# A change to a kernel

A Trainium2 kernel in raw Bass. Each change is traced through the code before it is run; then its result is given, and at the end why.

## The inputs

From the reference program:

~~~python
D_MODEL = 1024
BATCH = 1
SEQ = 1024
DEPTH = 1
GRID_W = 64
CTX_LEN = 256
HEAD_DIM = 64
A_HEADS = 8
A_KV_HEADS = 2
A_WINDOW = 128
A_BLOCK = 128
B_HEADS = 8
NA_MAX_KH = 8
NA_KW = 16
NA_ROW_BLOCK = 2
A_WIDTH = A_HEADS * HEAD_DIM
A_KV_WIDTH = A_KV_HEADS * HEAD_DIM
B_WIDTH = B_HEADS * HEAD_DIM
MIX_WIDTH = A_WIDTH + B_WIDTH
IN_COLS = A_WIDTH + 2 * A_KV_WIDTH + 3 * B_WIDTH
FFN_HIDDEN = -(-8 * D_MODEL // (3 * 256)) * 256
N_MOD = 6
ROPE_BASE = 10000.0
EPS = 1e-6
CHUNK = 64
D_MIX = D_MODEL
D_A = D_MIX // 2
D_B = D_MIX - D_A
A_HEADS_2 = 4
A_HEAD_DIM = D_A // A_HEADS_2
B_HEADS_2 = 4
B_DK = D_B // 2
B_DV = D_B
B_HEAD_K = B_DK // B_HEADS_2
B_HEAD_V = B_DV // B_HEADS_2
B_GATE_RANK = 16
B_GATE_TAU = 16.0
D_FF = 4 * D_MODEL
D_IN = 2 * D_A + 2 * B_DK + 2 * B_DV + B_GATE_RANK
_drawn_inputs = setup_inputs
def setup_inputs(seed=0):
    out = dict(first_inputs(seed))
    for name, value in second_inputs(seed + 1).items():
        if name != "x":
            out[name + "_2"] = value
    return out
def setup_inputs(seed=0):
    import zlib
    import numpy as np
    out = dict(_drawn_inputs(seed))
    spreads = {}
    factors = {'norm1_g': 4.218,
     'qn_a': 8.0,
     'kn_a': 8.0,
     'sink_a': 8.0,
     'qn_b': 8.0,
     'kn_b': 8.0,
     'rpb_b': 8.0,
     'on_a': 3.521,
     'on_b': 3.519,
     'norm2_g': 2.826,
     'gmlp_ln_g_2': 19.262,
     'gmlp_ln_b_2': 45.446,
     'gla_out_g_2': 10.122,
     'gmlp_bs_2': 8.0,
     'gmlp_out_g_2': 6.361,
     'post_mix_g_2': 2.957,
     'pre_ff_g_2': 2.773,
     'post_ff_g_2': 3.1}
    for name, (base, spread) in spreads.items():
        noise = np.random.default_rng([zlib.crc32(name.encode()), seed]).standard_normal(out[name].shape)
        drawn = base * np.exp(spread * noise) if base else spread * noise
        out[name] = __import__('jax').numpy.asarray(drawn.astype(out[name].dtype))
    for name, factor in factors.items():
        out[name] = (out[name] * factor).astype(out[name].dtype)
    return out
~~~

## The kernel

This version passes the check below. Parts that the changes do not touch are left out, as marked.

~~~python
from contextlib import ExitStack
import numpy as np
import concourse.bass as bass
from concourse import mybir
F32 = mybir.dt.float32
F32R = mybir.dt.float32r
ALU = mybir.AluOpType
ACT = mybir.ActivationFunctionType
AX_X = mybir.AxisListType.X
ds = bass.ds
P = 128
D = 1024
S = 1024
# ... lines 14 to 38 left out
def program(nc, t, out):
# ... lines 40 to 130 left out
    with ctx:
# ... lines 132 to 219 left out
        def norm_tile(pool, j, before, width, groups=1):
# ... lines 221 to 244 left out
        def turned(b, bank0=4, step=2):
            return ps[:, bank0 + step * b:bank0 + step * b + 2, :].rearrange("p a (k n) -> p (a k) n", n=P)
        def turn_tile(pe, j, b, before, bank0=4, step=2):
# ... lines 248 to 256 left out
        def turned_hi(act, j, b, before, bank0=4, at=0, step=2):
            act.wait_ge(tr_done, before + 1)
            act.wait_ge(tr_done, before + j + 1)
            act.activation(tile_cols(ht_hi, j + at), turned(b, bank0, step), ACT.Copy).then_inc(th_done, 1)
        def turned_lo(dve, j, b, before, bank0=4, at=0, step=2):
            dve.wait_ge(th_done, before + j + 1)
            dve.tensor_tensor(tile_cols(ht_lo, j + at), turned(b, bank0, step), tile_cols(ht_hi, j + at).bitcast(F32), ALU.subtract).then_inc(tl_done, 1)
        def norms_pool(pool, n, before, width, groups=1, shift=None, shifts=0):
# ... lines 265 to 275 left out
        def turn_act(act, n, before, used, at=0):
# ... lines 277 to 281 left out
        def turn_dve(dve, n, before, source, gain, shifted=False, at=0):
# ... lines 283 to 305 left out
        def split_lo(dve, p, slot):
            dve.wait_ge(w_hi_done, p + 1)
            dve.tensor_tensor(w_lo[:, slot, :], staged(p)[:, :], w_hi[:, slot, :].bitcast(F32), ALU.subtract).then_inc(w_lo_done, 1)
# ... lines 309 to 378 left out
        def heads_dve(dve, panel, before, p_next, tiles, t0, d0, sq0, n, mods=None):
# ... lines 380 to 483 left out
        def keys_dve(dve):
            dve_q(dve, 0, 0, 0)
            for j in range(10):
                dve.wait_ge(kt_hi, j + 1)
                dve.tensor_tensor(kt[:, :, 1, j * P:(j + 1) * P], turned_keys(j), kt[:, :, 0, j * P:(j + 1) * P].bitcast(F32),
                                  ALU.subtract).then_inc(kt_lo, 1)
# ... lines 490 to 732 left out
        def dve_q(dve, ph, i, n):
            dve.wait_ge(qh_done, quad(ph, i, n) + 1)
            dve.tensor_tensor(q_t[:, n // 4, 1, :], ps[:, 6, :], q_t[:, n // 4, 0, :].bitcast(F32), ALU.subtract).then_inc(ql_done, 1)
# ... lines 736 to 861 left out
        def quarter_dve(dve, q):
# ... lines 863 to 866 left out
            low = dve.tensor_tensor(quarter(out_lo0, q), quarter(out_raw, q), quarter(out_hi0, q).bitcast(F32), ALU.subtract)
# ... lines 868 to 1064 left out
        P1, P2, P6, P5, P7, P3, P4 = range(7)
        FIRST = (P1, P2, P3, P5, P7, P6, P4)
        DOWN = ("P1", "P5", "P6", "P3", "P7", "P2", "P4")
# ... lines 1068 to 1072 left out
        def seven(tag, n, kinds, w_up, w_down, rows_at, t_at, act_at, s_at, side_at, tiny_at, first=None):
# ... lines 1074 to 1077 left out
            if first is None:
                names = ("sq", "ms", "rs", "scaled", "rows", "mixed", "turned", "hi7", "lo7", "w_sum", "w_hi", "w_lo", "made", "kept",
                         "joined", "silu_done", "acted", "act_sum", "sum_stored", "t_sum", "a2_hi", "a2_lo", "w2_hi", "w2_lo",
                         "step_done", "bank_done", "y_copy", "y_add")
                (f.sq, f.ms, f.rs, f.scaled, f.rows, f.mixed, f.turned, f.hi7, f.lo7, f.w_sum, f.w_hi, f.w_lo, f.made, f.kept,
# ... lines 1083 to 1088 left out
                (f0.sq, f0.ms, f0.rs, f0.scaled, f0.rows, f0.mixed, f0.turned, f0.hi7, f0.lo7, f0.w_sum, f0.w_hi, f0.w_lo, f0.made, f0.kept,
# ... lines 1090 to 1092 left out
            else:
                (f.sq, f.ms, f.rs, f.scaled, f.rows, f.mixed, f.turned, f.hi7, f.lo7, f.w_sum, f.w_hi, f.w_lo, f.made, f.kept,
                 f.joined, f.silu_done, f.acted, f.act_sum, f.sum_stored, f.t_sum, f.a2_hi, f.a2_lo, f.w2_hi, f.w2_lo,
                 f.step_done, f.bank_done, f.y_copy, f.y_add) = (
                     first.sq, first.ms, first.rs, first.scaled, first.rows, first.mixed, first.turned, first.hi7, first.lo7, first.w_sum,
# ... lines 1098 to 1103 left out
                f0.mixed, f0.turned, f0.hi7, f0.lo7 = 16, 24, 24, 24
# ... lines 1105 to 1126 left out
            def x_of(part, b, k):
                if b in (P1, P2):
                    return (ht_hi, ht_lo)[part][:, (4 if b == P2 else 0) + k, 0:512]
                if b in (P5, P3):
                    return (ht_hi, ht_lo)[part][:, (4 if b == P3 else 0) + k, 512:1024]
                return (t_hi, t_lo)[part][(P6, P7, P4).index(b)][:, k, :]
            def late_block(part, g, j):
                cols = slice(j * P, (j + 1) * P)
                high = slice(512 + j * P, 512 + (j + 1) * P)
                if g == 0:
                    return (ht_hi, ht_lo)[part][:, 4:8, high]
                if g == 1:
                    return (ht_hi, ht_lo)[part][:, 0:4, high]
                return (t_hi, t_lo)[part][(3, 2, 4).index(g)][:, :, cols]
            def late_at(e):
                return 4 + (e % 4 if e < 12 else (e - 12) % 3)
            def bank_late(e):
                return ps[:, late_at(e), :].rearrange("p (k n) -> p k n", n=P)
            def place_of(q, b):
                return 7 * q + (FIRST.index(b) if q == 0 else b)
            def w_at(q, b):
                return {P6: P3, P3: P6}.get(b, b) if q == 0 else b
            def half(j, k):
                return rows[:, j, 512 * k:512 * (k + 1)]
            f.row = lambda j: rows[:, j, :]
            def square_row(act, j, source):
                if j:
                    act.wait_ge(f.sq, f0.sq + j)
                act.activation(junk[:, :], source, ACT.Square, accum_out=sq_sum[:, j:j + 1]).then_inc(f.sq, 1)
            def root_row(pool, j):
                pool.wait_ge(f.sq, f0.sq + j + 1)
                pool.tensor_scalar(sq_ms[:, j:j + 1], sq_sum[:, j:j + 1], 1.0 / D, EPS, ALU.mult, ALU.add).then_inc(f.ms, 1)
                pool.wait_ge(f.ms, f0.ms + j + 1)
                pool.tensor_tensor(sq_rs[:, j:j + 1], sq_ms[:, j:j + 1], neg_half[:, 0:1], ALU.pow).then_inc(f.rs, 1)
            def turn_row(pe, j):
                pe.wait_ge(f.rows, f0.rows + j + 1)
                if j >= 2:
                    pe.wait_ge(f.lo7, f0.lo7 + j - 1)
                for k in range(KT):
                    mm = pe.transpose(ps[:, 4 + 2 * (j % 2) + k // 4, (k % 4) * P:(k % 4 + 1) * P],
                                      rows[:, j, k * P:(k + 1) * P], ident[:, :])
                mm.then_inc(f.turned, 1)
            def turn_block(pe, g, j):
                e = 4 * g + j
                if g == 0:
                    pe.wait_ge(f.rows, f0.rows + 4 + j + 1)
                else:
                    pe.wait_ge(f.mixed, f0.mixed + (2 * j + 1, 2 * j + 2, 8 + j + 1, 12 + j + 1)[g - 1])
                held = [x for x in range(e) if late_at(x) == late_at(e)]
                pe.wait_ge(f.lo7, f0.lo7 + (3 + j // 2 if g == 0 else 4 + held[-1] + 1))
                source = (half(4 + j, 1), half(j, 0), half(4 + j, 0), half(4 + j, 1), half(j, 1))[g]
                for k in range(4):
                    mm = pe.transpose(ps[:, late_at(e), k * P:(k + 1) * P], source[:, k * P:(k + 1) * P], ident[:, :])
                mm.then_inc(f.turned, 1)
            def row_hi(act, j):
                act.wait_ge(f.turned, f0.turned + j + 1)
                act.activation(tile_cols(ht_hi, j), turned(j % 2), ACT.Copy).then_inc(f.hi7, 1)
            def row_lo(dve, j):
                dve.wait_ge(f.hi7, f0.hi7 + j + 1)
                dve.tensor_tensor(tile_cols(ht_lo, j), turned(j % 2), tile_cols(ht_hi, j).bitcast(F32), ALU.subtract).then_inc(f.lo7, 1)
            def block_hi(act, g, j):
                act.wait_ge(f.turned, f0.turned + 4 + 4 * g + j + 1)
                act.activation(late_block(0, g, j), bank_late(4 * g + j), ACT.Copy).then_inc(f.hi7, 1)
            def block_lo(dve, g, j):
                dve.wait_ge(f.hi7, f0.hi7 + 4 + 4 * g + j + 1)
                dve.tensor_tensor(late_block(1, g, j), bank_late(4 * g + j), late_block(0, g, j).bitcast(F32), ALU.subtract).then_inc(f.lo7, 1)
            def mix_first(dve, j):
                a, c, d = half(j, 0), half(4 + j, 0), half(4 + j, 1)
                dve.wait_ge(f.turned, f0.turned + j + 1)
                dve.wait_ge(f.rows, f0.rows + 4 + j + 1)
# ... lines 1197 to 1211 stand in the diff
                c, kind = q // per, q % per
                if q >= 2:
                    sp.wait_ge(f.w_lo, f0.w_lo + 7 * (q - 1))
                sp.dma_start(slot(q)[:, :, :], panel_of(t[w_up[kind]], c * PN)).then_inc(f.w_in[q % 2], 16)
            def w_block(q, K, part):
                return slot(q)[:, 4 * K:4 * K + 4, part * P:(part + 1) * P]
            def w_source(q, b):
                return (w_block(q, 0, 0), w_block(q, 1, 0), w_s2[:, :, :], w_s1[:, :, :], w_block(q, 0, 1), w_block(q, 1, 0),
                        w_block(q, 1, 1))[b]
            def weight_hi(act, q, b):
                if b in (P6, P5, P7, P3):
                    act.wait_ge(f.w_sum, f0.w_sum + 4 * q + {P6: 2, P5: 1, P7: 3, P3: 4}[b])
                else:
                    act.wait_ge(f.w_in[q % 2], f0.w_in[q % 2] + 16 * (q // 2 + 1))
                if q:
                    act.wait_ge(f.made, f0.made + place_of(q - 1, {P6: P3, P3: P6}.get(b, b) if q == 1 else b) + 1)
                act.activation(w7_hi[w_at(q, b)][:, :, :], w_source(q, b), ACT.Copy).then_inc(f.w_hi, 1)
            def weight_lo(dve, q, b):
                dve.wait_ge(f.w_hi, f0.w_hi + place_of(q, b) + 1)
                dve.tensor_tensor(w7_lo[w_at(q, b)][:, :, :], w_source(q, b), w7_hi[w_at(q, b)][:, :, :].bitcast(F32), ALU.subtract).then_inc(f.w_lo, 1)
            def weight_sum(dve, q, i):
                a11, a12, a21, a22 = w_block(q, 0, 0), w_block(q, 1, 0), w_block(q, 0, 1), w_block(q, 1, 1)
                if i == 0:
                    dve.wait_ge(f.w_in[q % 2], f0.w_in[q % 2] + 16 * (q // 2 + 1))
                    if q:
                        dve.wait_ge(f.w_lo, f0.w_lo + 7 * (q - 1) + (6 if q == 1 else 4))
                    out, x, y, op = w_s1[:, :, :], a21, a22, ALU.add
                elif i == 1:
                    dve.wait_ge(f.w_sum, f0.w_sum + 4 * q + 1)
                    out, x, y, op = w_s2[:, :, :], w_s1[:, :, :], a11, ALU.subtract
                elif i == 2:
                    dve.wait_ge(f.w_sum, f0.w_sum + 4 * q + 1)
                    out, x, y, op = a21, a11, a21, ALU.subtract
                else:
                    dve.wait_ge(f.w_sum, f0.w_sum + 4 * q + 2)
                    dve.wait_ge(f.w_lo, f0.w_lo + 7 * q + 2)
                    out, x, y, op = a12, a12, w_s2[:, :, :], ALU.subtract
                dve.tensor_tensor(out, x, y, op).then_inc(f.w_sum, 1)
            def bank(q, b):
                if q == 0:
                    return ps[:, (0, 1, 7, 3, 0, 2, 4)[b], :]
                return ps[:, (7 * q + b) % 4, :]
            JOINED = {P2: 1, P6: 2, P5: 5, P7: 4, P3: 6, P4: 7}
            def product(pe, q, b):
                pe.wait_ge(f.w_lo, f0.w_lo + place_of(q, b) + 1)
                if q == 0:
                    pe.wait_ge(f.lo7, f0.lo7 + {P1: 4, P2: 4, P3: 8, P5: 12, P7: 16, P6: 20, P4: 24}[b])
                    if b == P7:
                        pe.wait_ge(f.kept, f0.kept + 1)
                elif q == 1 and b < 4:
                    pe.wait_ge(f.joined, f0.joined + JOINED[(P5, P7, P2, P3)[b]])
                else:
                    before, held = (7 * q + b - 4) // 7, (7 * q + b - 4) % 7
                    if held == P1:
                        pe.wait_ge(f.kept, f0.kept + before + 1)
                    else:
                        pe.wait_ge(f.joined, f0.joined + 7 * before + JOINED[held])
                for k in range(4):
                    pe.matmul(bank(q, b), w7_hi[w_at(q, b)][:, k, :], x_of(0, b, k), start=(k == 0), stop=False)
                    pe.matmul(bank(q, b), w7_hi[w_at(q, b)][:, k, :], x_of(1, b, k), start=False, stop=False)
                    mm = pe.matmul(bank(q, b), w7_lo[w_at(q, b)][:, k, :], x_of(0, b, k), start=False, stop=(k == 3))
                mm.then_inc(f.made, 1)
            def parts(q):
                c = q // per
                c11, c21, c22, c12 = (((gate if gated and q % 2 == 0 else acts[c % len(acts)]))[:, x, :] for x in range(4))
                return c11, c21, c22, c12
            def keep(act, q):
                act.wait_ge(f.made, f0.made + place_of(q, P1) + 1)
                if q:
                    act.wait_ge(f.joined, f0.joined + 7 * (q - 1) + 2)
                act.activation(c1[:, :], bank(q, P1), ACT.Copy).then_inc(f.kept, 1)
            def join(dve, q, i):
                c11, c21, c22, c12 = parts(q)
                done = f0.joined + 7 * q
                made = (P2, P6, P5, P7, P7, P3, P4)[i]
                dve.wait_ge(f.made, f0.made + place_of(q, made) + 1)
                if i == 0:
                    c = q // per
                    dve.wait_ge(f.kept, f0.kept + q + 1)
                    if q == 0:
                        dve.wait_ge(f.turned, f0.turned + 24)
# ... lines 1293 to 1300 left out
                out, x, b = ((c11, c1[:, :], P2), (c21, c1[:, :], P6), (c12, c21, P5), (c21, c21, P7), (c22, c21, P5), (c12, c12, P3),
                             (c21, c21, P4))[i]
# ... lines 1303 to 1320 left out
            def sum_of(dve, c, i):
# ... lines 1322 to 1327 left out
                x, y, op = ((c12, c22, ALU.add), (sums[:, 0, :], c11, ALU.subtract), (c11, c12, ALU.subtract),
                            (c21, sums[:, 1, :], ALU.subtract))[i]
# ... lines 1330 to 1348 left out
            def tick_act(act, q, b):
                if b == P1:
                    keep(act, q)
                if q + 1 < Q:
                    weight_hi(act, q + 1, b)
                elif b == P3:
                    step_act(act, 0)
                elif b == P4:
                    step_act(act, 1)
                    step_act(act, 2)
                for i in {P6: (0,), P3: (1,), P4: (2, 3)}.get(b, ()):
# ... lines 1360 to 1363 left out
            def tick_dve(dve, q, b):
                for i in {P2: (0,), P6: (1,), P5: (2,), P7: (3, 4), P3: (5,), P4: (6,)}.get(b, ()):
                    join(dve, q, i)
                if q + 1 < Q:
                    weight_lo(dve, q + 1, b)
                    if b in (P1, P2, P6, P5):
                        weight_sum(dve, q + 1, {P1: 0, P2: 1, P6: 2, P5: 3}[b])
                elif b == P3:
                    step_dve(dve, 0)
                elif b == P4:
                    step_dve(dve, 1)
                    step_dve(dve, 2)
                if gated and q % 2:
                    for i in {P2: (0,), P7: (1,), P3: (2,), P4: (3,)}.get(b, ()):
# ... lines 1378 to 1380 left out
                if q == Q - 1 and b == P4:
# ... lines 1382 to 1392 left out
            free_at = (P2 + 1, P5 + 1, P3 + 1, P4 + 1)
# ... lines 1394 to 1446 left out
            def t_sum(dve, s):
                i, c = s // n, s % n
                if i in (1, 2, 4, 5):
# ... lines 1450 to 1455 left out
                    dve.tensor_tensor(dst[:, :], x[:, :], y[:, :], ALU.subtract).then_inc(f.t_sum, 1)
            def step_dve(dve, s):
# ... lines 1458 to 1461 left out
                dve.tensor_tensor(a_lo[r][:, :], a_raw[s % LOOK][:, :], a_hi[r][:, :].bitcast(F32), ALU.subtract).then_inc(f.a2_lo, 1)
                dve.wait_ge(f.w2_hi, f0.w2_hi + s + 1)
                dve.tensor_tensor(b_lo[r][:, :], b_source(s)[:, :], b_hi[r][:, :].bitcast(F32), ALU.subtract).then_inc(f.w2_lo, 1)
                if s // n == 5:
                    t_sum(dve, s)
            def down_bank(i, j):
                return ps[:, (4 if DOWN[i] in ("P1", "P6", "P7", "P4") else 0) + j, :]
# ... lines 1469 to 1515 left out
                    if i == 2:
                        dve.wait_ge(f.y_copy, f0.y_copy + 4 + j + 1)
                        dve.tensor_tensor(y21, y11, down_bank(i, j), ALU.add).then_inc(f.y_add, 1)
                        dve.wait_ge(f.y_add, f0.y_add + 2 * j + 1)
                        dve.tensor_tensor(y12, y21, y22, ALU.add).then_inc(f.y_add, 1)
                    elif i == 3:
                        dve.wait_ge(f.y_add, f0.y_add + 2 * j + 2)
                        dve.tensor_tensor(y12, y12, down_bank(i, j), ALU.add).then_inc(f.y_add, 1)
                    elif i == 4:
                        dve.wait_ge(f.y_add, f0.y_add + 2 * j + 2)
                        dve.tensor_tensor(y21, y21, down_bank(i, j), ALU.add).then_inc(f.y_add, 1)
                        dve.wait_ge(f.y_add, f0.y_add + 12 + 2 * j + 1)
                        dve.tensor_tensor(y22, y22, y21, ALU.add).then_inc(f.y_add, 1)
                    else:
                        dve.wait_ge(f.y_add, f0.y_add + 2 * j + 1)
                        dve.tensor_tensor(y11, y11, down_bank(i, j), ALU.add).then_inc(f.y_add, 1)
            def down_sp(sp, beside):
                for s in range(LOOK, 7 * n):
                    step_sp(sp, s)
                    beside(sp, s)
            def down_pe(pe):
                for s in range(7 * n - TAIL):
                    step_pe(pe, s)
            def down_act(act, beside):
                for s in range(3, 7 * n):
                    step_act(act, s)
                    if s % n == 2 and s // n in (1, 2):
                        copies_act(act, s // n - 1)
                    beside(act, s)
            def down_dve(dve, beside):
                for s in range(3, 7 * n):
                    step_dve(dve, s)
                    if s % n == 2 and s // n in (3, 4, 5, 6):
                        adds_dve(dve, s // n - 1)
                    beside(dve, s)
            f.square_row, f.root_row = square_row, root_row
            f.turn_row, f.turn_block, f.row_hi, f.row_lo, f.block_hi, f.block_lo = turn_row, turn_block, row_hi, row_lo, block_hi, block_lo
            f.mix_first, f.mix_second, f.mix_third = mix_first, mix_second, mix_third
            f.load, f.weight_hi, f.weight_lo, f.weight_sum, f.product = load, weight_hi, weight_lo, weight_sum, product
            f.up_sp, f.tick_act, f.tick_dve, f.Q = up_sp, tick_act, tick_dve, Q
            f.down_sp, f.down_pe, f.down_act, f.down_dve, f.tail_pe, f.down_bank = down_sp, down_pe, down_act, down_dve, tail_pe, down_bank
            return f
        def blocks_pe(pe, f, evac):
            pe.wait_ge(dense_evac, evac - 3)
            f.product(pe, 0, P1)
            f.turn_block(pe, 0, 0)
            f.turn_block(pe, 0, 1)
            pe.wait_ge(dense_evac, evac - 2)
            f.product(pe, 0, P2)
            f.turn_block(pe, 0, 2)
            f.turn_block(pe, 0, 3)
            for j in range(3):
                f.turn_block(pe, 1, j)
            pe.wait_ge(dense_evac, evac)
            f.product(pe, 0, P3)
            f.turn_block(pe, 1, 3)
            for j in range(3):
                f.turn_block(pe, 2, j)
            f.product(pe, 0, P5)
            f.turn_block(pe, 2, 3)
            for j in range(3):
                f.turn_block(pe, 3, j)
            f.product(pe, 0, P7)
            f.turn_block(pe, 3, 3)
            f.turn_block(pe, 4, 0)
            f.turn_block(pe, 4, 1)
            f.product(pe, 0, P6)
            f.turn_block(pe, 4, 2)
            f.turn_block(pe, 4, 3)
            f.product(pe, 0, P4)
# ... lines 1586 to 1601 stand in the diff
                    f.block_hi(act, g, j)
            for b in (P6, P5, P7, P3, P4):
                f.tick_act(act, 0, b)
            for q in range(1, f.Q):
                for b in range(7):
                    f.tick_act(act, q, b)
        def blocks_dve(dve, f):
            f.mix_first(dve, 2)
            for j in range(4):
                f.block_lo(dve, 0, j)
            f.mix_first(dve, 3)
            for j in range(4):
                f.block_lo(dve, 1, j)
# ... lines 1615 to 1638 stand in the diff
        f1 = seven("swiglu", CH1, "gu", ("w_gate", "w_up"), "w_down", k_off, (nat, nat + 16384, k_off + 32768),
                   (k_off + 8192, k_off), k_off + 16384, units(ht, 14, 24, 26, 28, 30), head_gain_at)
        def first_weights_act(act, f, before, behind):
            act.wait_ge(dense_done, before)
            for b in (P1, P2, P3, P5):
                f.weight_hi(act, 0, b)
        def first_weights_dve(dve, f):
            for i in range(3):
                f.weight_sum(dve, 0, i)
            f.weight_lo(dve, 0, P1)
            f.weight_lo(dve, 0, P2)
            f.weight_sum(dve, 0, 3)
            f.weight_lo(dve, 0, P3)
            f.weight_lo(dve, 0, P5)
        OUT_COL = [0, 1, 2, 3, 1, 0]
        OUT_PART = [(0, 0), (1, 0), (2, 0), (3, 0), (2, 4), (3, 4), (4, 4), (5, 4)]
        OUT_STAGE = [out_raw, stage, stage_x, stage, stage, stage_x]
        OUT_LANDED = {1: weights_landed(P_O + 1), 2: (w_landed_2, 64), 3: weights_landed(P_O + 3), 4: weights_landed(P_O + 4),
                      5: (w_landed_2, 80)}
        OUT_FREE = {3: D_O + 8, 4: D_O + 20, 5: D_O + 24}
        OUT_END = D_O + 32
        def out_w(x):
            return (out_hi0[:, :], out_lo0[:, :]) if x == 0 else (w_hi[:, x % 2, :], w_lo[:, x % 2, :])
        def out_load(sp, x):
            sp.dma_start(OUT_STAGE[x][:, :].rearrange("p (k n) -> p k n", k=KT),
                         panel_of(t["w_out"], OUT_COL[x] * PN)).then_inc(OUT_LANDED[x][0], 16)
        def out_split_hi(act, x):
            act.wait_ge(*OUT_LANDED[x])
            if x in OUT_FREE:
                act.wait_ge(dense_done, OUT_FREE[x])
            act.activation(out_w(x)[0], OUT_STAGE[x][:, :], ACT.Copy).then_inc(w_hi_done, 1)
        def out_split_lo(dve, x):
            dve.wait_ge(w_hi_done, P_O + x + 1)
            dve.tensor_tensor(out_w(x)[1], OUT_STAGE[x][:, :], out_w(x)[0].bitcast(F32), ALU.subtract).then_inc(w_lo_done, 1)
        def out_bank(h, i):
            return ps[:, 4 + i if h < 2 else i, 0:PN]
        def out_tile(pe, h, i):
            x, first = OUT_PART[h]
            if i == 0:
                pe.wait_ge(w_lo_done, P_O + x + 1)
            if h == 2:
                pe.wait_ge(tl_done, T_O + NT)
            else:
                pe.wait_ge(tl_done, T_O + first + i + 1)
                pe.wait_ge(dense_evac, D_O + 4 * h + i + 1 - 4)
            wh, wl = (w.rearrange("p (k n) -> p k n", k=KT) for w in out_w(x))
            for k in range(KT):
                a, b = (s[:, k, (first + i) * P:(first + i + 1) * P] for s in (ht_hi, ht_lo))
                pe.matmul(out_bank(h, i), a, wh[:, k, :], start=(k == 0), stop=False)
                pe.matmul(out_bank(h, i), a, wl[:, k, :], start=False, stop=False)
                mm = pe.matmul(out_bank(h, i), b, wh[:, k, :], start=False, stop=(k == KT - 1))
            mm.then_inc(dense_done, 1)
        def merge_sp(sp):
            def x_row(j):
                sp.wait_ge(xn_done, T_O + j + 1)
                sp.dma_start(q_nat[:, j, :], t["x"][0, j * P:(j + 1) * P, :]).then_inc(x_in[j], 16)
            def x1_row(j):
                sp.wait_ge(merged, (12 if j < 4 else 24) + j + 1)
                sp.dma_start(x1_dram[j * P:(j + 1) * P, :], q_nat[:, j, :]).then_inc(x1_stored, 16)
            sp.dma_start(mod_2[:, 0, :], mod_dram[0].partition_broadcast(P)).then_inc(g1_in, 16)
            out_load(sp, 1)
            for j in range(4):
                x_row(j)
            out_load(sp, 2)
            sp.wait_ge(w_lo_done, P_O + 2)
            out_load(sp, 3)
            for j in range(1, 3):
                sp.dma_start(mod_2[:, j, :], mod_dram[j].partition_broadcast(P)).then_inc(mod2_in, 16)
            sp.wait_ge(tr_done, T_O + NT)
            sp.dma_start(norm2[:, :], t["norm2_g"][0].partition_broadcast(P)).then_inc(norm2_in, 16)
            for j in range(4, NT):
                x_row(j)
            sp.wait_ge(w_lo_done, P_O + 4)
            out_load(sp, 5)
            out_load(sp, 4)
            for j in range(4):
                x1_row(j)
            sp.wait_ge(w_lo_done, P_O + 5)
            f1.load(sp, 0)
            sp.wait_ge(w_lo_done, P_O + 6)
            f1.load(sp, 1)
            for j in range(4, NT):
                x1_row(j)
        def merge_pool(pool):
# ... lines 1723 to 1728 stand in the diff
            for h in range(8):
                for i in range(4):
                    out_tile(pe, h, i)
                    if (h, i) in OUT_TURN:
                        out_turn(pe, OUT_TURN[h, i])
                    if (h, i) in OUT_ROW:
                        f1.turn_row(pe, OUT_ROW[h, i])
            blocks_pe(pe, f1, OUT_END)
        def merge_act(act):
            def square(j):
                act.wait_ge(merged, (12 if j < 4 else 24) + j + 1)
                f1.square_row(act, j, q_nat[:, j, :])
            def row(j):
                act.wait_ge(dense_done, D_O + 16)
                f1.row_hi(act, j)
            out_hi(act, 1)
            sum_b(act, NT - 1)
            out_hi(act, 2)
            out_split_hi(act, 1)
            out_hi(act, 3)
            out_hi(act, 4)
            out_hi(act, 5)
            out_split_hi(act, 2)
            out_hi(act, 6)
            out_hi(act, 7)
            out_split_hi(act, 3)
            for j in range(4):
                square(j)
            row(0)
            out_split_hi(act, 4)
            row(1)
            row(2)
            out_split_hi(act, 5)
            row(3)
            act.wait_ge(dense_done, D_O + 28)
            for b in (P1, P2, P3, P5):
                f1.weight_hi(act, 0, b)
                if b == P2:
                    square(4)
            for j in range(5, NT):
                square(j)
            act.wait_ge(dense_done, OUT_END)
            act.wait_ge(x1_stored, 16 * NT)
            blocks_act(act, f1)
        def merge_dve(dve):
            def merge(h, i):
                x, first = OUT_PART[h]
                n, j = 4 * h + i, first + i
                cols = slice(OUT_COL[x] * PN, (OUT_COL[x] + 1) * PN)
                dve.wait_ge(dense_done, D_O + n + 1)
                if n == 0:
                    dve.wait_ge(g1_in, 16)
                if n >= 2:
                    dve.wait_ge(merged, n - 1)
                dve.tensor_tensor(tmp[:, n % 2, :], out_bank(h, i), mod_2[:, 0, cols], ALU.mult).then_inc(dense_evac, 1)
                dve.wait_ge(dense_evac, D_O + n + 1)
                if h in (0, 4):
                    dve.wait_ge(x_in[j], 32)
                dve.tensor_tensor(q_nat[:, j, cols], q_nat[:, j, cols], tmp[:, n % 2, :], ALU.add).then_inc(merged, 1)
            def modulate(k):
                if k == 0:
                    dve.wait_ge(gain2_done, 1)
                    dve.wait_ge(tr_done, T_O + NT)
                    dve.wait_ge(dense_done, D_O + 4)
                dve.wait_ge(f1.rs, k + 1)
                dve.wait_ge(merged, (12 if k < 4 else 24) + k + 1)
                dve.scalar_tensor_tensor(out=f1.row(k), in0=q_nat[:, k, :], scalar=f1.roots[:, k:k + 1], in1=mod_2[:, 2, :],
                                         op0=ALU.mult, op1=ALU.mult).then_inc(f1.scaled, 1)
                dve.wait_ge(f1.scaled, k + 1)
# ... lines 1798 to 1936 left out
        def swiglu_dve(dve):
# ... lines 1938 to 1958 left out
            def beside(dve, s):
# ... lines 1960 to 1971 left out
                if s == 3 * N1 + 6:
                    dve.wait_ge(w_hi_done, P_Z + 1)
                    dve.tensor_tensor(z0_lo[:, :], z0_raw[:, :], z0_hi[:, :].bitcast(F32), ALU.subtract).then_inc(w_lo_done, 1)
# ... lines 1975 to 2340 left out
        def gates_dve(dve):
            for g in range(4):
                dve.wait_ge(la_step, 8 + g + 1)
                dve.scalar_tensor_tensor(out=two(la, g), in0=ps[:, 4 + g, :], scalar=0.0, in1=two(la, g),
                                         op0=ALU.min, op1=ALU.subtract).then_inc(la_done, 1)
# ... lines 2346 to 2400 left out
        def project_dve(dve):
            split_z(dve, 1)
            dve.wait_ge(lr_split, 1)
            dve.tensor_tensor(w_lr_lo[:, :, :], w_lr[:, :, :], w_lr_hi[:, :, :].bitcast(F32), ALU.subtract).then_inc(lr_split, 1)
            split_z(dve, 2)
            dve.wait_ge(mix_in, 16)
            dve.memset(ws[0:CH, :, CH:P], 0.0).then_inc(ws_zero, 1)
            split_z(dve, 3)
            split_z(dve, 4)
            normalise_v(dve)
            split_z(dve, 5)
            gmlp_dve(dve)
            gates_dve(dve)
            split_z(dve, 6)
            grown_dve(dve)
            split_z(dve, 7)
            zeros_dve(dve)
            dve.wait_ge(mix_in, 48)
            for j in range(NT):
                finish_a(dve, j)
            split_z(dve, 8)
            for j in range(NT):
                advance(dve, j)
                mask(dve, j)
                if j >= 3:
                    scale_b(dve, j - 3)
                if j == 2:
                    split_z(dve, 9)
                if j == 6:
                    split_z(dve, 10)
            for j, n in enumerate((1, 2, 2)):
                scale_b(dve, 5 + j)
                for k in range(n):
                    finish_b(dve, (0, 1, 3)[j] + k)
            finish_b(dve, 5)
            finish_b(dve, 6)
        def normalise_v(dve):
            dve.wait_ge(ln_in, 32)
            dve.wait_ge(vrs_step, 2)
            for j in range(NT):
                dve.scalar_tensor_tensor(out=zv[:, j, :], in0=zv[:, j, :], scalar=neg_mean[:, j:j + 1], in1=ln_gain[:, 0, :],
                                         op0=ALU.add, op1=ALU.mult).then_inc(vn_step, 1)
                dve.wait_ge(vn_step, 2 * j + 1)
                dve.scalar_tensor_tensor(out=zv[:, j, :], in0=zv[:, j, :], scalar=v_rs[:, j:j + 1], in1=ln_gain[:, 1, :],
                                         op0=ALU.mult, op1=ALU.add).then_inc(vn_step, 1)
        x_res = at("x_res", [NT, D], F32, k_off)
        gain_m = at("gain_m", [D], F32, rope_at)
        gain_g = at("gain_g", [D], F32, k_off + 32768)
        gm_in, added, gg_in, x3_stored = sem("gm_in"), sem("added"), sem("gg_in"), sem("x3_stored")
        m_sq, m_ms, m_rs, m_scaled = sem("m_sq"), sem("m_ms"), sem("m_rs"), sem("m_scaled")
        x3_dram = nc.dram_tensor("x3_dram", [S, D], F32, kind="Internal").ap()
        LAG_M = 5
        f2 = seven("ff", CH2, "h", ("w_ff1_2",), "w_ff2_2", nat, (k_off, k_off + 16384, k_off + 32768),
                   (nat, nat + 8192), nat + 16384, units(k_off, 16, 17, 18, 19, 20), head_gain_at + 96, f1)
        def leave_sp(sp):
            load_weights(sp, P_M + 1, panel_of(t["w_out_2"], PN))
            sp.wait_ge(o_done, NT)
            sp.dma_start(gain_m[:, :], t["post_mix_g_2"][0].partition_broadcast(P)).then_inc(gm_in, 16)
            sp.dma_start(gain_g[:, :], t["pre_ff_g_2"][0].partition_broadcast(P)).then_inc(gg_in, 16)
            sp.wait_ge(tr_done, T_M + NT)
            for j in range(NT):
                sp.dma_start(x_res[:, j, :], x2_dram[j * P:(j + 1) * P, :]).then_inc(x_in[j], 16)
            for p in range(2, 4):
                load_weights(sp, P_M + p, panel_of(t["w_out_2"], p * PN))
            f2.load(sp, 1)
            sp.wait_ge(w_lo_done, P_M + 4)
            f2.load(sp, 0)
            for j in range(NT):
                sp.wait_ge(added, j + 1)
                sp.dma_start(x3_dram[j * P:(j + 1) * P, :], x_res[:, j, :]).then_inc(x3_stored, 16)
        def leave_pool(pool):
            for j in range(NT + 2):
                if j < NT:
                    pool.wait_ge(m_sq, j + 1)
                    pool.tensor_scalar(msq[:, 8 + j:9 + j], sumsq[:, 8 + j:9 + j], 1.0 / D, EPS, ALU.mult, ALU.add).then_inc(m_ms, 1)
                    pool.wait_ge(m_ms, j + 1)
# ... lines 2477 to 2482 stand in the diff
                pe.wait_ge(b_done, j + 1)
                if j == 0:
                    pe.wait_ge(st_done, 30)
                    pe.wait_ge(o_evac, NT)
                pe.wait_ge(tl_done, T_M + j - 1)
                for k in range(KT):
                    src = (zu if k < 4 else zvb)[:, j, (k % 4) * P:(k % 4 + 1) * P]
                    mm = pe.transpose(ps[:, 4 + 2 * (j % 2) + k // 4, (k % 4) * P:(k % 4 + 1) * P], src, ident[:, :])
                mm.then_inc(tr_done, 1)
            turn_mixed(0)
            turn_mixed(1)
            pe.wait_ge(dense_evac, D_M)
            for j in rows_pe(pe, P_M, P_M % 2, NT, T_M, D_M):
                if j + 2 < NT:
                    turn_mixed(j + 2)
            for p in range(1, 4):
                for j in rows_pe(pe, P_M + p, (P_M + p) % 2, NT, T_M, D_M + NT * p):
                    if p == 3 and j >= LAG_M:
                        f2.turn_row(pe, j - LAG_M)
            f2.turn_row(pe, 3)
            blocks_pe(pe, f2, D_M + 4 * NT)
        def leave_act(act):
            for j in range(2):
                turned_hi(act, j, j, T_M)
            for p in range(4):
                if p < 3:
                    split_hi(act, P_M + p + 1, (P_M + p + 1) % 2, used=(dense_done, D_M + NT * p))
                else:
                    first_weights_act(act, f2, D_M + 3 * NT, D_M + 4 * NT)
                for j in range(NT + (2 if p == 3 else 0)):
                    if j < NT:
                        act.wait_ge(dense_done, D_M + NT * p + j + 1)
                        if p == 0:
                            if j + 2 < NT:
                                turned_hi(act, j + 2, j % 2, T_M)
                            if j < 4:
                                act.wait_ge(b_done, 2 * j + 1)
                            else:
                                act.wait_ge(tr_done, T_M + 2 * (j - 4) + 1)
                        elif j == 0:
                            act.wait_ge(tr_done, T_M + NT)
                            act.wait_ge(b_done, NT)
                        act.activation(q_nat[:, j, p * PN:(p + 1) * PN], ps[:, j % 4, 0:PN], ACT.Copy).then_inc(dense_evac, 1)
                    if p == 3 and j < NT:
                        act.wait_ge(dense_evac, D_M + NT * p + j + 1)
                        act.wait_ge(m_sq, j) if j else act.wait_ge(ss_done, T_M)
                        act.activation(junk[:, :], q_nat[:, j, :], ACT.Square, accum_out=sumsq[:, 8 + j:9 + j]).then_inc(m_sq, 1)
                    if p == 3 and j >= 2:
                        act.wait_ge(added, j - 1)
                        act.wait_ge(m_sq, min(j + 1, NT))
                        f2.square_row(act, j - 2, x_res[:, j - 2, :])
                    if p == 3 and LAG_M <= j < LAG_M + 4:
                        act.wait_ge(dense_done, D_M + 3 * NT + j - LAG_M + 1)
                        f2.row_hi(act, j - LAG_M)
            act.wait_ge(dense_done, D_M + 4 * NT)
            act.wait_ge(x3_stored, 16 * NT)
            blocks_act(act, f2)
        def leave_dve(dve):
            for j in range(NT):
                if j == 1:
                    finish_b(dve, 7)
                dve.wait_ge(th_done, T_M + j + 1)
                dve.tensor_tensor(ht_lo[:, :, j * P:(j + 1) * P], turned(j % 2),
                                  ht_hi[:, :, j * P:(j + 1) * P].bitcast(F32), ALU.subtract).then_inc(tl_done, 1)
            for p in range(1, 4):
                split_lo(dve, P_M + p, (P_M + p) % 2)
            first_weights_dve(dve, f2)
            dve.wait_ge(gm_in, 16)
            dve.wait_ge(gg_in, 16)
# ... lines 2552 to 2558 left out
            def scale(k):
                dve.wait_ge(f2.rs, f2.before.rs + k + 1)
                dve.wait_ge(added, k + 1)
                dve.scalar_tensor_tensor(out=f2.row(k), in0=x_res[:, k, :], scalar=f2.roots[:, k:k + 1], in1=gain_g[:, :],
                                         op0=ALU.mult, op1=ALU.mult).then_inc(f2.rows, 1)
            for j in range(1, NT + 3):
# ... lines 2565 to 2568 left out
                if LAG_M <= j < LAG_M + 4:
                    f2.row_lo(dve, j - LAG_M)
                if j in (7, 8):
                    f2.mix_first(dve, j - 7)
            blocks_dve(dve, f2)
# ... lines 2574 to 2580 left out
        def ffn_sp(sp):
            f2.up_sp(sp)
# ... lines 2583 to 2588 left out
            f2.down_sp(sp, beside)
            for j in range(NT):
                sp.wait_ge(e_done, j + 1)
                sp.dma_start(out[0, j * P:(j + 1) * P, :], f2.y[:, j, :]).then_inc(out_stored, 16)
# ... lines 2593 to 2604 left out
        def ffn_pe(pe):
            f2.down_pe(pe)
            for j in range(4):
                f2.tail_pe(pe, j)
        def ffn_act(act):
# ... lines 2610 to 2613 left out
            def beside(act, s):
                if 5 * N2 + 4 <= s < 5 * N2 + 8:
                    j = s - 5 * N2 - 4
                    act.wait_ge(f2.y_add, f2.before.y_add + 12 + 2 * j + 2)
                    square(j, f2.y[:, 4 + j, 512:1024], e_part[:, 4 + j:5 + j])
                if 6 * N2 + 4 <= s < 6 * N2 + 8:
                    j = s - 6 * N2 - 4
                    act.wait_ge(f2.y_add, f2.before.y_add + 20 + j + 1)
                    square(4 + j, f2.y[:, j, :], e_sum[:, j:j + 1])
            f2.down_act(act, beside)
            for j in range(4):
                act.wait_ge(e_last, j + 1)
                square(8 + j, f2.y[:, 4 + j, 0:512], e_sum[:, 4 + j:5 + j])
        def ffn_dve(dve):
            def scale(j):
                dve.wait_ge(e_rs, j + 1)
                dve.scalar_tensor_tensor(out=f2.y[:, j, :], in0=f2.y[:, j, :], scalar=e_root[:, j:j + 1], in1=gain_e[:, :],
# ... lines 2631 to 2633 left out
                dve.tensor_tensor(f2.y[:, j, :], f2.y[:, j, :], x3[:, j, :], ALU.add).then_inc(e_done, 1)
            def last(j):
                part = f2.y[:, 4 + j, 0:512]
                dve.wait_ge(f2.bank_done, f2.before.bank_done + 24 + j + 1)
                dve.wait_ge(f2.y_add, f2.before.y_add + 24)
                dve.tensor_tensor(part, part, f2.down_bank(6, j), ALU.add).then_inc(e_last, 1)
# ... lines 2640 to 2645 left out
            f2.down_dve(dve, beside)
# ... lines 2647 to 2731 left out
~~~

## The check

Each version is built for the chip and then run in the instruction-level simulator with its race detector on. The run must end, and the outputs must be finite and agree with the reference within bounds. A version can fail by a data race, a semaphore race, a deadlock, NaN or inf, wrong values, a read of memory that it has not written, or a refusal by the build. The simulator fills memory that was never written with NaN and refuses most reads of bytes that still belong to an earlier tile.

## Change 1, to the kernel above

~~~diff
--- before.py
+++ after.py
@@ -1197,15 +1197,15 @@
                 dve.tensor_tensor(a, c, a, ALU.subtract).then_inc(f.mixed, 1)
                 dve.wait_ge(f.mixed, f0.mixed + 2 * j + 1)
                 dve.tensor_tensor(c, d, c, ALU.subtract).then_inc(f.mixed, 1)
-            def mix_second(dve, j):
+            def mix_second(pool, j):
                 a, d = half(j, 0), half(4 + j, 1)
-                dve.wait_ge(f.turned, f0.turned + 4 + j + 1)
-                dve.wait_ge(f.mixed, f0.mixed + 2 * j + 2)
-                dve.tensor_tensor(d, d, a, ALU.subtract).then_inc(f.mixed, 1)
-            def mix_third(dve, j):
+                pool.wait_ge(f.turned, f0.turned + 4 + j + 1)
+                pool.wait_ge(f.mixed, f0.mixed + 8 + j)
+                pool.tensor_tensor(d, d, a, ALU.subtract).then_inc(f.mixed, 1)
+            def mix_third(pool, j):
                 b, d = half(j, 1), half(4 + j, 1)
-                dve.wait_ge(f.mixed, f0.mixed + 8 + j + 1)
-                dve.tensor_tensor(b, b, d, ALU.subtract).then_inc(f.mixed, 1)
+                pool.wait_ge(f.mixed, f0.mixed + 12 + j)
+                pool.tensor_tensor(b, b, d, ALU.subtract).then_inc(f.mixed, 1)
             def slot(q):
                 return stages[q % 2]
             def load(sp, q):
@@ -1586,16 +1586,20 @@
             for q in range(1, f.Q):
                 for b in range(7):
                     f.product(pe, q, b)
+        def blocks_pool(pool, f):
+            for j in range(4):
+                f.mix_second(pool, j)
+            for j in range(4):
+                f.mix_third(pool, j)
         def blocks_act(act, f):
             for g in range(2):
                 for j in range(4):
                     f.block_hi(act, g, j)
-            f.weight_hi(act, 0, P7)
+            for b in (P7, P6, P4):
+                f.weight_hi(act, 0, b)
             f.tick_act(act, 0, P1)
             for j in range(4):
                 f.block_hi(act, 2, j)
-            f.weight_hi(act, 0, P6)
-            f.weight_hi(act, 0, P4)
             f.tick_act(act, 0, P2)
             for g in (3, 4):
                 for j in range(4):
@@ -1615,24 +1619,11 @@
             f.weight_lo(dve, 0, P7)
             for j in range(4):
                 f.block_lo(dve, 2, j)
-            f.mix_second(dve, 0)
-            f.mix_second(dve, 1)
-            f.block_lo(dve, 3, 0)
-            f.mix_second(dve, 2)
-            f.block_lo(dve, 3, 1)
-            f.mix_second(dve, 3)
-            f.block_lo(dve, 3, 2)
             f.weight_lo(dve, 0, P6)
-            f.mix_third(dve, 0)
-            f.block_lo(dve, 3, 3)
-            f.mix_third(dve, 1)
-            f.block_lo(dve, 4, 0)
-            f.mix_third(dve, 2)
-            f.block_lo(dve, 4, 1)
-            f.mix_third(dve, 3)
             f.weight_lo(dve, 0, P4)
-            f.block_lo(dve, 4, 2)
-            f.block_lo(dve, 4, 3)
+            for g in (3, 4):
+                for j in range(4):
+                    f.block_lo(dve, g, j)
             for q in range(f.Q):
                 for b in range(7):
                     f.tick_dve(dve, q, b)
@@ -1723,6 +1714,7 @@
             norm_tile(pool, NT - 1, T_O, AW, 2)
             for j in range(NT):
                 f1.root_row(pool, j)
+            blocks_pool(pool, f1)
         OUT_TURN = {(0, 0): 2, (0, 1): 3, (0, 2): 4, (1, 0): 5, (1, 1): 6, (1, 2): 7}
         OUT_ROW = {(4, 2): 0, (5, 0): 1, (5, 2): 2, (6, 0): 3}
         def merge_pe(pe):
@@ -2477,6 +2469,7 @@
                     pool.tensor_tensor(rstd[:, 8 + j:9 + j], msq[:, 8 + j:9 + j], neg_half[:, 8 + j:9 + j], ALU.pow).then_inc(m_rs, 1)
                 if j >= 2:
                     f2.root_row(pool, j - 2)
+            blocks_pool(pool, f2)
         def leave_pe(pe):
             def turn_mixed(j):
                 pe.wait_ge(a_done, j + 1)
~~~

### Trace

1. Hunks in order.
 - `mix_second`/`mix_third` move to the Pool queue. Their waits on `f.mixed` become `8 + j` and `12 + j` (were `2j+2` and `8+j+1`). Buffers: `rows` halves (j,0), (j,1), (4+j,1).
 - New `blocks_pool`: four seconds, then four thirds.
 - `blocks_act`: `weight_hi(0, P6)` and `weight_hi(0, P4)` move before `tick_act(0, P1)` and the g=2 `block_hi` calls. Semaphore `w_hi`; buffers `w7_hi[P3]`, `w7_hi[P4]`.
 - `blocks_dve`: the eight mixes leave. `weight_lo` P6 and P4 run right after `block_lo(2, 3)`, then g=3 and g=4.
 - `merge_pool` and `leave_pool` end with `blocks_pool`.

2. Count on `f.mixed`. `mix_first(j)` increments twice, taking it to 2, 4, 6, 8. Pool second 0 waits for 8 and makes 9. Second 3 waits for 11 and makes 12. Third 0 waits for 12 and makes 13. Third 3 waits for 15 and makes 16. PE waits in `turn_block`: g=1 1,3,5,7; g=2 2,4,6,8; g=3 9..12; g=4 13..16. Each names the increment that makes its data. f2 starts from `f0.mixed = 16`, matching 16 per use.

3. Can Pool increments meet a wait meant for DVE's? The first Pool increment comes only after 8, so all DVE increments of that use have landed. DVE's own wait `2j + 1` is at most 7. In f2, DVE's first increment follows f1's Pool work: `join` 0 waits `f.turned` at f0+24, whose g=4 transposes waited for 16. No mixture is possible.

4. Memory of `mix_second`: it writes d = half(4+j,1) and reads a = half(j,0). Earlier readers of d are `turn_block(0, j)`, closed by `pool.wait_ge(f.turned, f0.turned + 4 + j + 1)`, and `mix_first`'s `c = d - c`, closed by `mixed >= 8`. a is final at 2j+1, below 8. `turn_block(1, j)` only reads a. The later reader of d, `turn_block(3, j)`, waits for 9+j.

5. Memory of `mix_third`: it writes b = half(j,1) and reads d. The earlier reader of b is `turn_row(j)`, ending at turned j+1. Pool has already seen turned 8. d is complete at 12, which third 0 waits for. Should the eight Q7 cores be suspected of reading each other's unfinished output? The Trainium skill's GPSIMD reference warns that consecutive Pool instructions are no barrier between cores. Here both operands keep their partitions, and the semaphore wait stands between seconds and thirds anyway. Reader `turn_block(4, j)` waits for 13+j.

6. Legality: `tensor_tensor` subtract on SBUF operands, no PSUM. Pool already runs `tensor_tensor` in `root_row`. The operands are the ones DVE took. The shared port with DVE only blocks. Names: `f.mix_second` and `f.mix_third` are exported, and `blocks_pool` is defined before both callers.

7. `w_hi` numbering. `place_of(0, .)` gives P1 0, P2 1, P3 2, P5 3, P7 4, P6 5, P4 6. New Act order: four first weights 1..4, P7 5, P6 6, P4 7, then `weight_hi(1, P1)` 8. `weight_lo(0, P6)` waits for 6 and P4 for 7, each met by its own increment. `weight_lo(1, P1)` waits for 8. Previously `weight_hi(1, P1)` made 6, and DVE was saved by `block_lo(3, 2)` standing in front of P6. That protection is gone, but the Act reorder replaces it. Correct.

8. Sources of the moved splits. P6 reads `w_s2`, waiting `w_sum` 2. P4 reads `w_block(0, 1, 1)`, which no `weight_sum` writes (outputs: w_s1, w_s2, a21, a12), and waits `w_in[0]`. `w_s2` is next overwritten by `weight_sum(1, 1)`, behind `weight_sum(1, 0)`, whose wait is `w_lo` 6, P6's own number. `load(2)` waits `w_lo` 7, after all reads of slot 0.

9. Destinations written earlier: `w7_hi[P3]`, `w7_lo[P3]`, `w7_hi[P4]`, `w7_lo[P4]`. Within the printed code no q=0 weight shares them, since P3 goes to slot P6. Could their addresses lie on `rows` or something freed only by later transposes? The allocation lines (1105 to 1126) are left out. The old code wrote both hi buffers before the g=3 transposes, when much of `rows` was live. `w7_lo[P4]` moves most, from after `block_lo(4, 1)`. Act has passed turned 12 by then, so all norm rows are finished. No printed line shows an overlap.

10. Deadlock walk. PE: P1, g=0 (0, 1), P2, g=0 (2, 3), g=1 (0..2), P3 (w_lo 3, lo7 8), g=1 last, g=2 (0..2), needing lo7 9, 10, 11. P5 needs lo7 12, from `block_lo(1, 3)`. Act: P7, P6, P4 need only sums and loads. `keep` needs made 1. `weight_hi(1, P1)` needs made 1 and slot 1 loaded. Then g=2 hi needs turned up to 16, after P5. DVE g=2 lo, then P6 and P4 with w_hi 6 and 7 already made. `turn_block(3, 0)` needs mixed 9 and lo7 13. P7 needs lo7 16, w_lo 5, kept 1. `tick_act(0, P2)` needs made 2. g=3: e=15 reuses bank 4 and needs lo7 17, from `block_lo(3, 0)`, which waits only hi7. g=4: e=16 needs lo7 18; e=19 has held 16 and needs 21. P6 needs w_lo 6, lo7 20; P4 needs 7 and 24. No cycle.

11. Pool's place in its queue: in `merge_pool` after `root_row(7)`, in `leave_pool` after the loop reaching `root_row(7)`. Squares 0..7 are issued by Act before `blocks_act`, so Pool arrives. Those roots do not depend on the mixes.

12. Did DVE order protect later writes to `rows`? Acts and sums appear to reuse that region. `join(0, 0)` on DVE waits turned 24, implying mixed 16 and so every Pool read and write done. `keep` writes c1 early, as it did while `rows` was live.

13. PSUM: banks 4 to 6 for e >= 12 are held by lo7 waits, and DVE's lo7 order is still g=2, 3, 4. P6's bank 7 last held e=11, freed by lo7 16.

14. Weighing: no fault found. The riskiest new access is Pool's write of half(4+j,1) against DVE and PE reads, closed by `mixed >= 8 + j` and `turned >= 5 + j`. The remaining doubt is the unprinted placement of the `w7` buffers. Forecast: the version should pass.

Verdict before the run: it passes the check (chance of passing: 88 in 100).

### Result

The version passed the check. It also gave the right result on a Trainium2 chip.

## Why change 1 passed

A near version failed with a data race:

~~~text
RaceCondition: Single-core race (core 0)
READ(swiglu_w7_hi5_8615) without proper synchronization with prior op WRITE(swiglu_w7_hi5_8615) which is Activation instruction #536, but this READ is only synchronized with Activation instructions through #535.
Prior Instruction I-21558 : ACT Activation wait:S[ff_w_sum]>=2 out=[dt.float32r@swiglu_w7_hi5_8615_set:[[512, 128], [1, 512]]] in=[dt.float32@swiglu_w_s2_8625_set:[[512, 128], [1, 512]], 0, 1, 0] func=ActivationFunctionType.Copy  update:S[ff_w_hi]++1
[cut]
~~~

From that version to this one:

~~~diff
--- before.py
+++ after.py
@@ -1596,10 +1596,9 @@
                 for j in range(4):
                     f.block_hi(act, g, j)
-            f.weight_hi(act, 0, P7)
+            for b in (P7, P6, P4):
+                f.weight_hi(act, 0, b)
             f.tick_act(act, 0, P1)
             for j in range(4):
                 f.block_hi(act, 2, j)
-            f.weight_hi(act, 0, P6)
-            f.weight_hi(act, 0, P4)
             f.tick_act(act, 0, P2)
             for g in (3, 4):
~~~

The easiest place to break is `weight_lo(0, P6)`. It waits for `f.w_hi` at `place_of(0, P6) + 1` = 6, a count that names no particular split. In this version Act issues P1, P2, P3, P5, then `for b in (P7, P6, P4)`, so P6's split makes 6, P4's makes 7, and `weight_hi(1, P1)` in `tick_act(0, P1)` makes 8. The counts follow `FIRST`, so each wait names its own write.

In the near version `tick_act(0, P1)` came before P6, so `weight_hi(1, P1)` made 6 and P6's split made 7. DVE reached `weight_lo(0, P6)` straight after `block_lo(2, 3)`, which follows Act only through `block_hi(2, 3)`. That matches "only synchronized with Activation instructions through #535", with the P6 split as #536: it waits `ff_w_sum` >= 2, reads `w_s2` and writes `w7_hi5`, since `w_at(0, P6)` is P3 = 5.

The kernel before the change had the same miscount. There `block_lo(3, 2)`, whose `block_hi` follows both splits on Act, stood before `weight_lo(0, P6)`.

The Pool mixes hold by the code's counts: seconds wait for 8 to 11 and thirds for 12 to 15, after all of `mix_first`. The completion count also covers the skill page's warning about Q7 cores.

The trace in hindsight. The forecast was right. Step 7 decided it: it recounted `w_hi` under the new Act order and saw that `block_lo(3, 2)` used to cover the miscount. Steps 2 to 5 close the move to Pool, and step 10's `lo7` numbers recount correctly.

Step 9 is false at "The old code wrote both hi buffers before the g=3 transposes". Those writes preceded the g=3 `block_hi` calls on Act. PE's `turn_block(3, 0)` waits for `mixed` 9 and `lo7` 13, neither of which orders it after them.

Step 9 on the `w7` addresses and step 12 on `c1` rested on left-out allocation lines. The simulator pass found no race there on the tested run, and the separate chip run gave the right result.

To carry over. When work moves to another engine and the instructions left on the old queue are regrouped, recount which increment on the producer's queue makes each awaited value, because instructions that used to stand in front of a read, here `block_lo(3, 0)` to `block_lo(3, 2)`, may have been the only thing ordering that read when its count named the wrong write.
